# A change to a kernel

A Trainium2 kernel in raw Bass. Each change is traced through the code before it is run; then its result is given, and at the end why.

## The inputs

From the reference program:

~~~python
D_MODEL = 1024
BATCH = 1
SEQ = 2048
DEPTH = 1
GRID_W = 64
CTX_LEN = 256
MIX_W = D_MODEL
HEAD_DIM = 64
GDN_W = MIX_W // 2
HGRN_W = MIX_W - GDN_W
GDN_HEADS = GDN_W // HEAD_DIM
HGRN_HEADS = HGRN_W // HEAD_DIM
CONV_W = 3
CHUNK = 64
D_FF = 4 * D_MODEL
N_MOD = 6
EPS = 1e-6
LB_FLOOR = 1e-30
IN_SIZES = (3 * GDN_W, GDN_W, 4 * GDN_HEADS, HGRN_W, HGRN_W, HGRN_W, HGRN_W, HGRN_W)
N_IN = 4 * GDN_W + 4 * GDN_HEADS + 5 * HGRN_W
kernel_name = 'hybrid_gdn_hgrn2_prefix_dit'
_drawn_inputs = setup_inputs
def setup_inputs(seed: int = 0) -> dict:
    key = jax.random.key(seed)
    ks = jax.random.split(key, 20)
    nrm = lambda k, shape, s: jax.random.normal(k, shape, jnp.float32) * s
    x = nrm(ks[0], (BATCH, SEQ, D_MODEL), 1.0)
    c = nrm(ks[1], (BATCH, D_MODEL), 1.0)
    ctx = nrm(ks[2], (BATCH, CTX_LEN, D_MODEL), 1.0)
    c_ctx = nrm(ks[3], (D_MODEL,), 1.0)
    w_mod = nrm(ks[4], (DEPTH, D_MODEL, N_MOD * D_MODEL), D_MODEL ** -0.5)
    b_mod = nrm(ks[5], (DEPTH, N_MOD * D_MODEL), 0.02)
    norm1_g = 1.0 + nrm(ks[6], (DEPTH, D_MODEL), 0.05)
    norm2_g = 1.0 + nrm(ks[7], (DEPTH, D_MODEL), 0.05)
    w_in = nrm(ks[8], (DEPTH, D_MODEL, N_IN), D_MODEL ** -0.5)
    conv_w = nrm(ks[9], (DEPTH, CONV_W, 3 * GDN_W), CONV_W ** -0.5)
    a_log = jnp.log(jax.random.uniform(ks[10], (DEPTH, 2, GDN_HEADS), jnp.float32, 1.0, 16.0))
    dt_bias = jnp.log(jnp.expm1(jax.random.uniform(ks[11], (DEPTH, 2, GDN_HEADS), jnp.float32, 1e-3, 1e-1)))
    gdn_norm_g = 1.0 + nrm(ks[12], (DEPTH, HEAD_DIM), 0.05)
    hgrn_norm_g = 1.0 + nrm(ks[13], (DEPTH, HEAD_DIM), 0.05)
    lb_logits = nrm(ks[14], (DEPTH, 2, HGRN_W), 0.5)
    w_out = nrm(ks[15], (DEPTH, MIX_W, D_MODEL), MIX_W ** -0.5)
    w_mlp1 = nrm(ks[16], (DEPTH, D_MODEL, D_FF), D_MODEL ** -0.5)
    w_mlp2 = nrm(ks[17], (DEPTH, D_FF, D_MODEL), D_FF ** -0.5)
    final_g = 1.0 + nrm(ks[18], (D_MODEL,), 0.05)
    return {'x': x, 'c': c, 'ctx': ctx, 'c_ctx': c_ctx, 'w_mod': w_mod, 'b_mod': b_mod,
            'norm1_g': norm1_g, 'norm2_g': norm2_g, 'w_in': w_in, 'conv_w': conv_w,
            'a_log': a_log, 'dt_bias': dt_bias, 'gdn_norm_g': gdn_norm_g, 'hgrn_norm_g': hgrn_norm_g,
            'lb_logits': lb_logits, 'w_out': w_out, 'w_mlp1': w_mlp1, 'w_mlp2': w_mlp2, 'final_g': final_g}
def setup_inputs(seed=0):
    import zlib
    import numpy as np
    out = dict(_drawn_inputs(seed))
    spreads = {}
    factors = {'ctx': 6.992, 'c_ctx': 5.646, 'gdn_norm_g': 3.738, 'hgrn_norm_g': 4.815}
    for name, (base, spread) in spreads.items():
        noise = np.random.default_rng([zlib.crc32(name.encode()), seed]).standard_normal(out[name].shape)
        drawn = base * np.exp(spread * noise) if base else spread * noise
        out[name] = __import__('jax').numpy.asarray(drawn.astype(out[name].dtype))
    for name, factor in factors.items():
        out[name] = (out[name] * factor).astype(out[name].dtype)
    return out
~~~

## The kernel

This version passes the check below. Parts that the changes do not touch are left out, as marked.

~~~python
from contextlib import ExitStack
import numpy as np
import concourse.bass as bass
from concourse import mybir
from concourse.alu_op_type import AluOpType as ALU
F32 = mybir.dt.float32
F32R = mybir.dt.float32r
I32 = mybir.dt.int32
ACT = mybir.ActivationFunctionType
AX_X = mybir.AxisListType.X
ds = bass.ds
P = 128
# ... lines 13 to 74 left out
def phase_front(nc, e):
# ... lines 76 to 79 left out
    with nc.cleanup_on_exit(), ExitStack() as ctx:
        def sb(n, s, dt=F32):
            return ctx.enter_context(nc.sbuf_tensor(n, s, dt))
        def sem(n):
            return nc.alloc_semaphore(name="n_" + n)
# ... lines 85 to 118 left out
        with nc.Block() as block:
# ... lines 120 to 158 left out
            def _(pe):
# ... lines 160 to 165 left out
                def turn(b, k):
                    g = 8 * b + k
                    if g >= 3:
                        pe.wait_ge(copied, g - 2)
                    for a in range(BLOCKS[b][0]):
                        if k == 0:
                            tile_in(pe, b, a)
                        last = nc.tensor.transpose(pt[:, g % 3, a * P:(a + 1) * P],
                                                   x_tile(b, a)[:, k // 4, k % 4 * P:(k % 4 + 1) * P], e.ident)
                    last.then_inc(turned, 1)
# ... lines 176 to 191 left out
                for k in range(3):
                    turn(0, k)
# ... lines 194 to 200 left out
                for k in range(3, KT):
                    turn(0, k)
                for b in range(1, 1 + NB):
                    turn(b, 0)
                    spread(b)
                    for k in range(1, KT):
                        turn(b, k)
            @block.scalar
            def _(act):
# ... lines 210 to 241 left out
                def copy(b, k):
# ... lines 243 to 246 left out
                    nc.scalar.activation(xt[:, g % RING, 0:n], pt[:, g % 3, 0:n], ACT.Copy).then_inc(copied, 1)
# ... lines 248 to 260 left out
                nc.scalar.activation(mrow[:, 0:2, :], mp[0:2, 0:2, :], ACT.Copy).then_inc(mrow_act, 1)
# ... lines 262 to 364 left out
def phase_project(nc, e):
    with ExitStack() as ctx:
        def sb(n, s, dt=F32):
            return ctx.enter_context(nc.sbuf_tensor(n, s, dt))
        def sem(n):
            return ctx.enter_context(nc.semaphore(n))
# ... lines 371 to 442 left out
        with nc.Block() as block:
# ... lines 444 to 583 left out
            def _(act):
                def split(q, n_in, groups, m=P):
# ... lines 586 to 588 left out
                    nc.scalar.activation(whi[:, q, :, 0:m], raw[:, q, :, 0:m], ACT.Copy).then_inc(w_hi, 1)
                act.wait_ge(w_in[0], 16)
                nc.scalar.activation(whi[:, 0].rearrange("p k (q r) -> p k q r", q=4),
                                     raw[:, 0, :, 0:AB_W].unsqueeze(2).to_broadcast([P, KT, 4, AB_W]), ACT.Copy).then_inc(w_hi, 1)
# ... lines 593 to 610 left out
                def begin(m, j):
# ... lines 612 to 618 left out
                    nc.scalar.activation(yrow[m % 2][:, at:at + w], pg[:, bank, 0:w], ACT.Copy, scale=tap(m, 1)).then_inc(begun, 1)
# ... lines 620 to 663 left out
                def one_kind(kind, col, has, b):
                    bl = blocks_of(has)
                    n = len(bl)
                    with act.Fori(0, TILES // 2) as i:
                        for u in range(2):
# ... lines 669 to 673 left out
                            for j, (bank, w, at, _, lat) in enumerate(bl):
# ... lines 675 to 691 left out
                                f = {"ga": ACT.Silu, "hq": ACT.Silu, "hv": ACT.Copy}.get(kind, ACT.Sigmoid)
# ... lines 693 to 777 left out
                                c0 = 4 * (kind == "hfb")
                                dve.tensor_copy(par[:, 0:1], e.onemlb[:, ds(tile + c0, 1)])
                                dve.tensor_copy(par[:, 1:2], e.lbf[:, ds(tile + c0, 1)]).then_inc(par_ready, 1)
                                dve.wait_ge(par_ready, i * 2 + (b.par + u + 1))
                                dve.wait_ge(act_y, i * 10 + (b.acty + 5 * u + 5))
                                dve.tensor_scalar(yrow[u][:, :], yrow[u][:, :], par[:, 0:1], par[:, 1:2], ALU.mult, ALU.add).then_inc(mul_done, 1)
                                dve.tensor_scalar(srow[:, :], srow[:, :], par[:, 0:1], None, ALU.mult).then_inc(mul_done, 1)
                                dve.wait_ge(mul_done, i * 4 + (b.mul + 2 * u + 2))
                                dve.sem_inc(y_ready[u], 1)
                            if kind == "hq":
                                dve.wait_ge(act_y, i * 8 + (b.acty + 4 * u + 4))
                                dve.tensor_scalar(yrow[u][:, 0:SEQ], yrow[u][:, 0:SEQ], float(HD) ** -0.5, None, ALU.mult).then_inc(mul_done, 1)
                                dve.wait_ge(mul_done, i * 2 + (b.mul + u + 1))
                                dve.sem_inc(y_ready[u], 1)
                walk(one_kind)
                dve.wait_ge(m_sums, MC)
                dve.tensor_tensor(e.mod[:, 16:48], modps, e.cols[:, V_BMOD + 16:V_BMOD + 48], ALU.add).then_inc(m_part, 1)
                dve.wait_ge(m_part, MC * (2 * KT - 1) + 1)
                dve.scalar_tensor_tensor(e.gain[:, 16:24], e.mod[:, 32:40], 1.0, e.cols[:, V_G2:V_G2 + 8], ALU.add, ALU.mult)
Q_GAM, Q_CN, Q_BETA, Q_KDEC, Q_EG, Q_EGO, Q_REST = range(7)
def at(i, n0, per, c):
    return n0 * per + c if i is None else i * per + (n0 * per + c)
def phase_gdn(nc, e):
    with nc.cleanup_on_exit(), ExitStack() as ctx:
        def sb(n, s, dt=F32):
            return ctx.enter_context(nc.sbuf_tensor(n, s, dt))
        def sem(n):
            return nc.alloc_semaphore(name=n)
        W = [2, PAIRS, CH]
        msk = sb("g_msk", [P, K_PAIR + 1 - K_INCL, P])
        rows = sb("g_rows", [72, 8, P])
        colq = sb("g_colq", [P, 7, NCH, 2, PAIRS])
        glq = sb("g_glq", [P, NCH, 2 * PAIRS])
        kqa, kqvb = sb("g_kqa", [P, 2, 2, PAIRS, CH]), sb("g_kqvb", [P, 2, 3, PAIRS, CH])
        grow = sb("g_grow", [P, *W])
        cola, colb, glb = sb("g_cola", [P, 3, 2, PAIRS]), sb("g_colb", [P, 3, 2, PAIRS]), sb("g_glb", [P, 2, PAIRS])
        dd, ee, ei, c1, c1e, c2 = (sb("g_" + n, [P, *W]) for n in ("dd", "ee", "ei", "c1", "c1e", "c2"))
        nn, nn2, tt, tt2, ttb, am, amb = (sb("g_" + n, [P, *W]) for n in ("nn", "nn2", "tt", "tt2", "ttb", "am", "amb"))
        txs, txs2 = sb("g_txs", [P, 2, *W]), sb("g_txs2", [P, 2, *W])
        kd, vt, z, vn, o1, o, s, s1 = (sb("g_" + n, [P, *W]) for n in ("kd", "vt", "z", "vn", "o1", "o", "s", "s1"))
        carry = sb("g_carry", [1, 8])
        pa, pc, pb, pd = (ctx.enter_context(nc.psum_tensor("g_p" + n, [P, 2, *W], F32)) for n in "acbd")
        const_in, rows_in, turned, prep, prep_a = (sem("g_" + n) for n in ("const", "rows_in", "turned", "prep", "prep_a"))
        kqa_in, kqvb_in, grow_in, o_out, go = (sem("g_" + n) for n in ("kqa_in", "kqvb_in", "grow_in", "oout", "go"))
        kkq_done, kv_turned, ks_done, qs_done = sem("g_kkq"), sem("g_kv"), sem("g_ks"), sem("g_qs")
        tz_done, kdvn_done, amvn_done = sem("g_tz"), sem("g_kdvn"), sem("g_amvn")
        tx_done, pa_done, pred_done = sem("g_tx"), sem("g_pa"), sem("g_pred")
        tx2_done, pa2_done, pred2_done = sem("g_tx2"), sem("g_pa2"), sem("g_pred2")
        tx_ready, tx2_ready = sem("g_txr"), sem("g_txr2")
        nn_ready, tt_half, tt_init, am_ready, kd_ready = sem("g_nn"), sem("g_tth"), sem("g_tti"), sem("g_am"), sem("g_kd")
        nn2_ready, tt2_ready, ttb_ready, amb_ready = sem("g_nn2"), sem("g_tt2"), sem("g_ttb"), sem("g_amb")
        z_half, z_ready, o1_ready, o_ready, s_ready = sem("g_zh"), sem("g_z"), sem("g_o1"), sem("g_o"), sem("g_s")
        vt_ready, vn_ready, exp_ready, s1_ready = sem("g_vt"), sem("g_vn"), sem("g_exp"), sem("g_s1")
        cola_ready, d_ready, abs_ready, c_half, c_ready = sem("g_cola"), sem("g_d"), sem("g_abs"), sem("g_ch"), sem("g_c")
        c1e_ready, ei_ready, colb_ready = sem("g_c1e"), sem("g_ei"), sem("g_colb")
        def slot(k):
            return msk[:, k - K_INCL, :]
        def wide(k):
            return slot(k).rearrange("p (g t) -> p g t", g=2).unsqueeze(2).to_broadcast([P, *W])
        def heads_first(t):
            return t.rearrange("p g (w y) t -> p y (g w) t", y=2)
        def blocks(k):
            return msk[:, k - K_INCL:k - K_INCL + 2, :].rearrange("p (o k) (w t) -> p o (k w) t", o=1, t=CH).to_broadcast([P, *W])
        def col(t):
            return t.unsqueeze(3).to_broadcast([P, *W])
        def halves(h):
            return slice(h * HD, (h + 1) * HD)
        def sources_first(t):
            return t.rearrange("p g (k b) t -> p k g b t", k=2)
        def steps(eng, first, body):
            first()
            body(None, 0, True, False, True)
            with eng.Fori(0, NCH - 2) as i:
                body(i, 1, True, True, True)
            body(None, NCH - 1, True, True, False)
            body(None, NCH, False, True, False)
        def chunks(i, n):
            if i is None:
                return n, NCH + CCH - 1 - n
            return i + n, i * (-1) + (NCH + CCH - 1 - n)
        with nc.Block() as block:
            @block.sync
            def _(sp):
                prime(sp, o_out)
                def load_rows(i, n):
                    for g in range(2):
                        v = e.sgam[g][ds(chunks(i, n)[g], 1)].rearrange("c (a h) t -> h c a t", h=2)
                        for h in range(2):
                            sp.dma_start(grow[h * HD:(h + 1) * HD, g:g + 1],
                                         v[h].unsqueeze(0).to_broadcast([HD, 1, PAIRS, CH])).then_inc(grow_in, 16)
                def load_kqa(i, n):
                    for g in range(2):
                        src = e.skqv[:, ds(chunks(i, n)[g], 1), 0:2 * PAIRS]
                        sp.dma_start(kqa[:, g].rearrange("p (c j) a t -> p c (j a t)", c=1),
                                     src.rearrange("p c j t -> p c (j t)")).then_inc(kqa_in, 16)
                def load_kqvb(i, n):
                    for g in range(2):
                        src = e.skqv[:, ds(chunks(i, n)[g], 1)]
# ... lines 876 to 908 left out
            def _(pe):
# ... lines 910 to 926 left out
                def turn(out, x, swap=0):
                    for g in range(2):
                        for w in range(2):
                            for b in range(2):
                                for y in range(2):
                                    last = nc.tensor.matmul(out(halves(y ^ swap & w), b, 2 * g + w), x(halves(b), g, 2 * w + y),
                                                            e.ident[halves(b), halves(b)], start=True, stop=True)
                    return last
# ... lines 935 to 960 left out
                def tile(t):
                    return lambda r, g, a: t[r, g, a, :]
                def side(t, w):
                    return lambda r, g, a: t[r, g, w, a, :]
                def chan(t, j):
                    return lambda r, g, a: t[r, g, j, a, :]
                def by_head(t, k):
                    return lambda r, g, a: t[r, a % 2, k, 2 * g + a // 2, :]
                def of_state(r, g, a):
                    return s[r, a % 2 ^ a // 2, 2 * g + a // 2, :]
                def first():
                    pe.wait_ge(rows_in, 16 * 8)
                    for j in range(8):
                        last = nc.tensor.transpose(
                            (pa, pc)[j // 4][:, 0].rearrange("p w a t -> p (w a t)")[:, 72 * (j % 4):72 * (j % 4) + 72],
                            rows[:, j, :], e.ident[0:72, 0:72])
                    last.then_inc(turned, 1)
                    pe.wait_ge(prep, 4)
                    pe.wait_ge(const_in, 16)
                    tot = pa[:, 1].rearrange("p w a t -> p (w a t)")
                    for d in range(2):
                        nc.tensor.matmul(tot[:, 144 * d:144 * d + 144], slot(K_SEL + d), colq[:, Q_GAM, :, d, :], start=True, stop=True)
                    nc.tensor.matmul(pc[:, 1].rearrange("p w a t -> p (w a t)")[:, 0:288], slot(K_PAIR),
                                     colq[:, Q_BETA], start=True, stop=True)
                    for d in range(2):
                        for h in range(2):
                            n = 2 * d + h
                            for b in range(2):
                                last = nc.tensor.matmul(
                                    pb[halves(b), 0].rearrange("p w a t -> p (w a t)")[:, 72 * n:72 * n + 72],
                                    slot(K_LAST + d)[:, halves(h)], colq[:, Q_GAM, :, d, b::2], start=True, stop=True)
                    last.then_inc(turned, 1)
                    pe.wait_ge(prep, 5)
                    pe.wait_ge(prep_a, 1)
                def body(i, n, a, c, pre):
                    m = n - 1
                    def gram():
                        pe.wait_ge(kqa_in, at(i, n, 32, 32))
                        if c:
                            pe.wait_ge(tx_ready, at(i, n, 3, 0))
                        pe.sem_inc(go, 1)
                        to_tokens(side(pa, 0), chan(kqa, 0), chan(kqa, 0))
                        to_tokens(side(pa, 1), chan(kqa, 0), chan(kqa, 1)).then_inc(kkq_done, 1)
                    def product(l):
                        if l == 0:
                            pe.wait_ge(tt_init, at(i, n, 1, 1))
                            pe.wait_ge(am_ready, at(i, n, 1, 1))
                        else:
                            pe.wait_ge(pred_done, at(i, n, 2, l))
                        pe.sem_inc(go, 1)
                        turn(side(pa, 1), tile(tt))
                        to_channels(side(pa, 0), tile(nn), tile(tt)).then_inc(tx_done, 1)
                    def grown(l):
                        pe.wait_ge(tx_ready, at(i, n, 3, l + 1))
                        pe.sem_inc(go, 1)
                        to_tokens(side(pa, 0), by_head(txs, 1), by_head(txs, 0)).then_inc(pa_done, 1)
                    def late_product(l):
                        pe.wait_ge(pred2_done, at(i, m, 3, l - 2))
                        pe.wait_ge(nn2_ready, at(i, m, 1, 1))
                        pe.sem_inc(go, 1)
                        turn(side(pc, 1), tile(tt2))
                        to_channels(side(pc, 0), tile(nn2), tile(tt2)).then_inc(tx2_done, 1)
                    def late_grown(l):
                        t = txs if l == 2 else txs2
                        if l == 2:
                            pe.wait_ge(tx_ready, at(i, m, 3, 3))
                            if i is not None or m:
                                pe.wait_ge(pred2_done, at(i, m, 3, 0))
                        else:
                            pe.wait_ge(tx2_ready, at(i, m, 2, l - 2))
                        pe.sem_inc(go, 1)
                        to_tokens(side(pc, 0), by_head(t, 1), by_head(t, 0)).then_inc(pa2_done, 1)
                    def kv():
                        pe.wait_ge(kqvb_in, at(i, m, 32, 32))
                        pe.wait_ge(s_ready, at(i, m, 1, 1))
                        pe.sem_inc(go, 1)
                        turn(side(pd, 0), chan(kqvb, 0), 1)
                        turn(side(pd, 1), chan(kqvb, 2)).then_inc(kv_turned, 1)
                    def ks():
                        pe.wait_ge(o_ready, at(i, m, 1, 1))
                        pe.sem_inc(go, 1)
                        to_tokens(side(pb, 0), chan(kqvb, 0), of_state).then_inc(ks_done, 1)
                    def qs():
                        pe.wait_ge(vt_ready, at(i, m, 1, 1))
                        pe.sem_inc(go, 1)
                        to_tokens(side(pd, 0), chan(kqvb, 1), of_state, False).then_inc(qs_done, 1)
                    def tz():
                        pe.wait_ge(pred2_done, at(i, m, 3, 3))
                        pe.wait_ge(z_ready, at(i, m, 1, 1))
                        pe.sem_inc(go, 1)
                        across(side(pb, 1), tile(ttb), tile(z)).then_inc(tz_done, 1)
                    def kdvn():
                        pe.wait_ge(vn_ready, at(i, m, 1, 1))
                        pe.wait_ge(o1_ready, at(i, m, 1, 1))
                        pe.sem_inc(go, 1)
                        keyed(side(pd, 1), tile(kd), tile(vn)).then_inc(kdvn_done, 1)
                    def amvn():
                        pe.wait_ge(amb_ready, at(i, m, 1, 1))
                        pe.sem_inc(go, 1)
                        back(side(pb, 0), tile(amb), tile(vn)).then_inc(amvn_done, 1)
                    if a:
                        gram()
                    if c:
                        kv()
                        late_grown(2)
                        late_product(3)
                    if a:
                        product(0)
                    if c:
# ... lines 1070 to 1074 left out
                        late_product(4)
                        qs()
                    if a:
                        product(1)
                    if c:
                        late_grown(4)
                    if a:
                        grown(1)
                    if c:
                        tz()
                    if a:
                        product(2)
                    if c:
                        kdvn()
                        amvn()
                steps(pe, first, body)
            @block.scalar
            def _(act):
                def distances(i, n):
                    act.wait_ge(d_ready, at(i, n, 1, 1))
                    nc.scalar.activation(dd[:, :, :, :], dd[:, :, :, :], ACT.Abs).then_inc(abs_ready, 1)
                def decays(i, n):
                    act.wait_ge(abs_ready, at(i, n, 1, 1))
                    if i is not None or n:
                        act.wait_ge(nn_ready, at(i, n, 1, 0))
                    nc.scalar.activation(ee[:, :, :, :], dd[:, :, :, :], ACT.Exp, scale=-1.0).then_inc(exp_ready, 1)
                def first():
                    act.wait_ge(prep, 5)
                    for d in range(2):
                        for h in range(2):
                            n = 2 * d + h
                            at_w = slice(2 * d + 1, 2 * d + 5, 3) if h else slice(2 * d, 2 * d + 6, 5)
                            src = pb[:, 0].rearrange("p w a t -> p (w a t)")[:, 72 * n:72 * n + 72].rearrange("p (c w) -> p c w", w=2)
                            last = nc.scalar.activation(glq[:, :, at_w], src[:, :, ::-1] if h else src, ACT.Exp)
                    last.then_inc(prep_a, 1)
                    distances(None, 0)
                    decays(None, 0)
                    nc.scalar.activation(colq[:, Q_EG], colq[:, Q_GAM], ACT.Exp)
                    nc.scalar.activation(colq[halves(0), Q_EGO], colq[halves(0), Q_GAM], ACT.Exp)
                    for w in range(2):
                        nc.scalar.activation(colq[halves(1), Q_EGO, :, :, 2 - 2 * w:4 - 2 * w],
                                             colq[halves(1), Q_GAM, :, :, 2 * w:2 * w + 2], ACT.Exp)
                        for h in range(2):
                            last = nc.scalar.activation(colq[halves(h ^ w), Q_KDEC, :, :, 2 * w:2 * w + 2],
                                                        colq[halves(h), Q_REST, :, :, 2 * w:2 * w + 2], ACT.Exp)
                    last.then_inc(prep_a, 1)
                def body(i, n, a, c, pre):
                    m = n - 1
                    def take(l):
                        act.wait_ge(tx_done, at(i, n, 3, l + 1))
                        nc.scalar.activation(txs[:, :, :, :, :], pa[:, :, :, :, :], ACT.Copy).then_inc(tx_ready, 1)
                    def late_take(l):
                        act.wait_ge(tx2_done, at(i, m, 2, l - 2))
                        nc.scalar.activation(txs2[:, :, :, :, :], pc[:, :, :, :, :], ACT.Copy).then_inc(tx2_ready, 1)
                    def keep_am():
                        act.wait_ge(am_ready, at(i, m, 1, 1))
                        if i is not None or m:
                            act.wait_ge(amvn_done, at(i, m, 1, 0))
                        nc.scalar.activation(amb[:, :, 0:2, :], am[:, :, 0:2, :], ACT.Copy)
                        nc.scalar.activation(amb[halves(1), :, 2:4, :], am[halves(0), :, 2:4, :], ACT.Copy)
                        nc.scalar.activation(amb[halves(0), :, 2:4, :], am[halves(1), :, 2:4, :], ACT.Copy).then_inc(amb_ready, 1)
                    def keep_inverse():
                        act.wait_ge(pred2_done, at(i, m, 3, 2))
                        if i is not None or m:
                            act.wait_ge(tz_done, at(i, m, 1, 0))
                        nc.scalar.activation(ttb[:, :, :, :], tt2[:, :, :, :], ACT.Copy).then_inc(ttb_ready, 1)
                    def hand_nn():
                        act.wait_ge(nn_ready, at(i, n, 1, 1))
                        if c:
                            act.wait_ge(tx2_done, at(i, m, 2, 2))
                        nc.scalar.activation(nn2[:, :, :, :], nn[:, :, :, :], ACT.Copy).then_inc(nn2_ready, 1)
                    def hand_tt():
                        act.wait_ge(pred_done, at(i, n, 2, 2))
                        nc.scalar.activation(tt2[:, :, :, :], tt[:, :, :, :], ACT.Copy).then_inc(tt2_ready, 1)
                    def vtake():
                        act.wait_ge(kd_ready, at(i, m, 1, 1))
                        nc.scalar.activation(heads_first(vt), pd[:, :, 1], ACT.Copy).then_inc(vt_ready, 1)
                    def vntake():
                        act.wait_ge(tz_done, at(i, m, 1, 1))
                        nc.scalar.activation(vn[:, :, :, :], pb[:, :, 1], ACT.Copy).then_inc(vn_ready, 1)
                    if c:
                        keep_am()
                        vtake()
                        late_take(3)
                    if a:
                        take(0)
                    if pre:
                        distances(i, n + 1)
                    if c:
                        keep_inverse()
                    if pre:
                        decays(i, n + 1)
                    if c:
                        late_take(4)
                    if a:
                        take(1)
                        hand_nn()
                    if c:
                        vntake()
                    if a:
                        hand_tt()
                        take(2)
                steps(act, first, body)
            @block.gpsimd
            def _(pool):
                def gaps(i, n):
                    nc.gpsimd.tensor_copy(cola[:, :, :, :].unsqueeze(2), colq[:, 0:3, ds(i + n if i is not None else n, 1)])\
                        .then_inc(cola_ready, 1)
                    pool.wait_ge(cola_ready, at(i, n, 1, 1))
                    pool.wait_ge(grow_in, at(i, n, 64, 64))
                    if i is not None or n:
                        pool.wait_ge(exp_ready, at(i, n, 1, 0))
                    nc.gpsimd.tensor_tensor(dd[:, :, :, :], grow[:, :, :, :], col(cola[:, Q_GAM]), ALU.subtract).then_inc(d_ready, 1)
                def seeds(i, n):
                    nc.gpsimd.tensor_tensor(c2[:, :, :, :], wide(K_EYE), col(cola[:, Q_BETA]), ALU.mult).then_inc(c_ready, 1)
                    nc.gpsimd.tensor_tensor(c1[:, :, :, :], wide(K_L1T), col(cola[:, Q_CN]), ALU.mult).then_inc(c_half, 1)
                    pool.wait_ge(c_half, at(i, n, 1, 1))
                    pool.wait_ge(exp_ready, at(i, n, 1, 1))
                    nc.gpsimd.tensor_tensor(c1e[:, :, :, :], c1[:, :, :, :], ee[:, :, :, :], ALU.mult).then_inc(c1e_ready, 1)
                    if i is not None or n:
                        pool.wait_ge(am_ready, at(i, n, 1, 0))
                    nc.gpsimd.tensor_tensor(ei[:, :, :, :], ee[:, :, :, :], wide(K_INCL), ALU.mult).then_inc(ei_ready, 1)
                def take_colb(i, n):
                    st = i + n if i is not None else n
                    nc.gpsimd.tensor_copy(colb[:, :, :, :].unsqueeze(2), colq[:, Q_KDEC:Q_REST, ds(st, 1)])
                    nc.gpsimd.tensor_copy(glb[:, :, :].rearrange("p g (o s) -> p o (g s)", o=1),
                                          glq[:, ds(st, 1)]).then_inc(colb_ready, 1)
                def first():
                    nc.gpsimd.memset(s[:, :, :, :], 0.0).then_inc(s_ready, 1)
                    pool.wait_ge(prep, 5)
                    pool.wait_ge(const_in, 16)
                    gaps(None, 0)
                    seeds(None, 0)
                    pool.wait_ge(prep_a, 2)
                def body(i, n, a, c, pre):
                    m = n - 1
                    if c:
                        pool.wait_ge(s_ready, at(i, m, 1, 1))
                        pool.wait_ge(colb_ready, at(i, m, 1, 1))
                        nc.gpsimd.tensor_tensor(s1[:, :, :, :], s[:, :, :, :], col(glb[:, :, :]), ALU.mult).then_inc(s1_ready, 1)
                    if a:
                        pool.wait_ge(tt_half, at(i, n, 1, 1))
                        pool.wait_ge(c_ready, at(i, n, 1, 1))
                        nc.gpsimd.tensor_tensor(tt[:, :, :, :], tt[:, :, :, :], c2[:, :, :, :], ALU.add).then_inc(tt_init, 1)
                    if pre:
                        pool.wait_ge(tt_init, at(i, n, 1, 1))
                        gaps(i, n + 1)
                        seeds(i, n + 1)
                    if a:
                        if c:
                            pool.wait_ge(o1_ready, at(i, m, 1, 1))
                            pool.wait_ge(s1_ready, at(i, m, 1, 1))
                        take_colb(i, n)
                steps(pool, first, body)
            @block.vector
            def _(dve):
                prime(dve, o_ready)
                def first():
                    dve.wait_ge(turned, 1)
                    for y, k in ((pa, Q_GAM), (pc, Q_BETA)):
                        v = y[:, 0].rearrange("p w a t -> p (w a t)")
                        for d in range(2):
                            src = v[:, 144 * d:144 * d + 144].rearrange("p (c a) -> p c a", a=PAIRS)
                            if d:
                                src = src[:, ::-1, :]
                            dve.tensor_copy(colq[:, k, :, d, :], src).then_inc(prep, 1)
                    dve.wait_ge(turned, 2)
                    dve.wait_ge(prep, 4)
                    tot = pa[:, 1].rearrange("p w a t -> p (w a t)")
                    for d in range(2):
                        near = tot[:, 144 * d:144 * d + 144].rearrange("p (c a) -> p c a", a=PAIRS)
                        dve.tensor_tensor(colq[:, Q_REST, :, d, :], near, colq[:, Q_GAM, :, d, :], ALU.subtract)
                    mate = pc[:, 1].rearrange("p w a t -> p (w a t)")[:, 0:288].rearrange("p (c d a) -> p c d a", d=2, a=PAIRS)
                    dve.tensor_tensor(colq[:, Q_CN], colq[:, Q_BETA], mate, ALU.mult).then_inc(prep, 1)
                def body(i, n, a, c, pre):
                    m = n - 1
                    def decay():
                        dve.wait_ge(exp_ready, at(i, n, 1, 1))
                        dve.wait_ge(kkq_done, at(i, n, 1, 1))
                        dve.wait_ge(c1e_ready, at(i, n, 1, 1))
                        if c:
                            dve.wait_ge(tt2_ready, at(i, n, 1, 0))
                        dve.tensor_tensor(heads_first(tt), pa[:, :, 0], heads_first(c1e), ALU.mult).then_inc(tt_half, 1)
                        if c:
                            dve.wait_ge(nn2_ready, at(i, n, 1, 0))
                        dve.tensor_tensor(heads_first(nn), pa[:, :, 0], heads_first(ee), ALU.mult).then_inc(nn_ready, 1)
                    def attend():
                        dve.wait_ge(ei_ready, at(i, n, 1, 1))
                        if c:
                            dve.wait_ge(amb_ready, at(i, n, 1, 0))
                        dve.tensor_tensor(heads_first(am), pa[:, :, 1], heads_first(ei), ALU.mult).then_inc(am_ready, 1)
                    def grow_block(l):
                        dve.wait_ge(pa_done, at(i, n, 2, l + 1))
                        dve.memset(carry[:, l:l + 1], 0.0)
                        dve.copy_predicated(heads_first(tt), blocks(K_LV + 2 * l).bitcast(I32), pa[:, :, 0]).then_inc(pred_done, 1)
                    def late_block(l):
                        dve.wait_ge(pa2_done, at(i, m, 3, l - 1))
                        t = tt2
                        if l == 2:
                            dve.wait_ge(tt2_ready, at(i, m, 1, 1))
                        if l == 4:
                            dve.wait_ge(ttb_ready, at(i, m, 1, 1))
                            t = ttb
                        dve.memset(carry[:, l:l + 1], 0.0)
                        dve.copy_predicated(heads_first(t), blocks(K_LV + 2 * l).bitcast(I32), pc[:, :, 0]).then_inc(pred2_done, 1)
                    def keys():
                        dve.wait_ge(kv_turned, at(i, m, 1, 1))
                        dve.wait_ge(colb_ready, at(i, m, 1, 1))
                        dve.tensor_tensor(heads_first(kd), pd[:, :, 0], heads_first(col(colb[:, Q_KDEC - 3])), ALU.mult).then_inc(kd_ready, 1)
                    def residual():
                        dve.wait_ge(ks_done, at(i, m, 1, 1))
                        dve.tensor_tensor(heads_first(z), pb[:, :, 0], heads_first(col(colb[:, Q_EG - 3])), ALU.mult).then_inc(z_half, 1)
                    def residual_end():
                        dve.wait_ge(z_half, at(i, m, 1, 1))
                        dve.wait_ge(vt_ready, at(i, m, 1, 1))
                        dve.tensor_tensor(z[:, :, :, :], z[:, :, :, :], vt[:, :, :, :], ALU.subtract).then_inc(z_ready, 1)
                    def carried():
                        dve.wait_ge(qs_done, at(i, m, 1, 1))
                        dve.tensor_tensor(heads_first(o1), pd[:, :, 0], heads_first(col(colb[:, Q_EGO - 3])), ALU.mult).then_inc(o1_ready, 1)
                    def state():
                        dve.wait_ge(kdvn_done, at(i, m, 1, 1))
                        dve.wait_ge(s1_ready, at(i, m, 1, 1))
                        dve.tensor_tensor(s[:, :, :, :], s1[:, :, :, :], pd[:, :, 1], ALU.add).then_inc(s_ready, 1)
                    def output():
                        dve.wait_ge(amvn_done, at(i, m, 1, 1))
                        dve.wait_ge(o1_ready, at(i, m, 1, 1))
                        dve.wait_ge(o_out, at(i, m, 32, 1))
                        dve.tensor_tensor(sources_first(o), sources_first(o1), pb[:, :, 0].rearrange("p k (g b) t -> p k g b t", g=2), ALU.add).then_inc(o_ready, 1)
                    if a:
                        decay()
                    if c:
                        late_block(2)
# ... lines 1307 to 1326 left out
def phase_hgrn_context(nc, e):
    with ExitStack() as ctx:
        def sb(n, s, dt=F32):
            return ctx.enter_context(nc.sbuf_tensor(n, s, dt))
        def sem(n):
            return ctx.enter_context(nc.semaphore(n))
# ... lines 1333 to 1339 left out
        with nc.Block() as block:
# ... lines 1341 to 1392 left out
            def _(act):
                act.wait_ge(vturned, 1)
                nc.scalar.activation(vt[:, :, :].rearrange("p (b a) t -> p b (a t)", b=2), ps[:, 0:2, :], ACT.Copy).then_inc(vcopied, 1)
                act.wait_ge(turned, 1)
                nc.scalar.activation(kt[:, :, :].rearrange("p (b a) t -> p b (a t)", b=4), ps[:, 0:4, :], ACT.Copy).then_inc(copied, 1)
def phase_hgrn_chunks(nc, e):
    with nc.cleanup_on_exit(), ExitStack() as ctx:
        def sb(n, s, dt=F32):
            return ctx.enter_context(nc.sbuf_tensor(n, s, dt))
        def sem(n):
            return nc.alloc_semaphore(name=n)
# ... lines 1404 to 1409 left out
        W = [HEADS, C2]
# ... lines 1411 to 1418 left out
        pf, pb = (ctx.enter_context(nc.psum_tensor(f"b_p{n}", [P, 2, HEADS, HD], F32)) for n in "fb")
        px = ctx.enter_context(nc.psum_tensor("b_px", [P, 2, HEADS, HD], F32))
        py = ctx.enter_context(nc.psum_tensor("b_py", [P, PAIRS, C2], F32))
# ... lines 1422 to 1431 left out
        def at(i, j, per, c):
            return j * per + c if i is None else i * (2 * per) + (j * per + c)
# ... lines 1434 to 1469 left out
        with nc.Block() as block:
# ... lines 1471 to 1726 left out
            def _(act):
                lo, hi = slice(0, HD), slice(HD, P)
                def keys(g, i, m):
                    act.wait_ge(k_in[g][m % 2], got(i, m, 32))
                    nc.scalar.activation(km[g][m % 2][lo], ks[g][m % 2][lo], ACT.Copy)
                    nc.scalar.activation(km[g][m % 2][hi], ks[g][m % 2][hi, :, ::-1], ACT.Copy).then_inc(km_first[g], 1)
                def head(g, i, m):
                    p = m % 2
                    act.wait_ge(v_turned[g], at(i, m, 1, 1))
                    nc.scalar.activation(vt[g][p][:, :, :], py[:, :, :], ACT.Copy).then_inc(vt_ready[g], 1)
                    act.wait_ge(seed[g], at(i, m, 1, 1))
                    nc.scalar.activation(am[g][p][:, :, :], px[:, 0, :, :], ACT.Copy).then_inc(a_seed[g], 1)
                def level(g, i, m, l):
                    p = m % 2
                    act.wait_ge(k_up[g], at(i, m, L2, l + 1))
                    nc.scalar.activation(half(km[g][p][hi], l, 1), half(ks[g][p][hi, :, ::-1], l, 1), ACT.Copy).then_inc(km_up[g], 1)
                    if l == L2 - 1:
                        act.wait_ge(level_done[g], at(i, m, L2, L2))
                        nc.scalar.activation(ax[g][p][:, :, :], pf[:, g], ACT.Copy).then_inc(a_last[g], 1)
                def tail(g, i, m):
# ... lines 1747 to 1752 left out
                    nc.scalar.activation(qdr[g][hi], qp[g][p][hi, :, ::-1], ACT.Copy).then_inc(qdr_ready[g], 1)
# ... lines 1754 to 1758 left out
                    nc.scalar.activation(kdt[:, :, :, :].rearrange("p h x d -> p x h d"), px[:, :, :, :], ACT.Copy).then_inc(kt_ready[g], 1)
                    act.wait_ge(qdr_ready[g], at(i, m, 1, 1))
                    act.dma_start(e.sqd[HD:P, :, ds(tok, C2)], qdr[g][hi]).then_inc(stored[g], 16)
                def outputs(g, i, m):
                    act.wait_ge(o_full[g], at(i, m, 1, 1))
                    out = (2 * m + g) * C2 if i is None else i * (4 * C2) + (2 * m + g) * C2
                    nc.scalar.activation(e.oi[:, :, ds(out, C2)].rearrange("p a (x t) -> p x a t", x=2),
                                         px[:, :, 0:PAIRS, :], ACT.Copy).then_inc(o_taken[g], 1)
# ... lines 1767 to 1908 left out
def phase_hgrn_states(nc, e):
    NS = NC2 + NL2
    with ExitStack() as ctx:
        def sb(n, s, dt=F32):
            return ctx.enter_context(nc.sbuf_tensor("s_" + n, s, dt))
        def sem(n):
            return ctx.enter_context(nc.semaphore("s_" + n))
# ... lines 1916 to 1923 left out
        G, at = TB // CH, nc.sbuf_base
# ... lines 1925 to 1933 left out
        with nc.Block() as block:
# ... lines 1935 to 2007 left out
            def _(act):
                def order(h):
# ... lines 2010 to 2012 left out
                    nc.scalar.activation(st[0:HD, h % 4], e.delta[0:HD, 1:1 + NL2, h, :], ACT.Copy).then_inc(ordered, 1)
                    nc.scalar.activation(st[HD:P, h % 4], e.delta[HD:P, 1:1 + NL2, h, :][:, ::-1], ACT.Copy).then_inc(ordered, 1)
# ... lines 2015 to 2024 left out
                nc.scalar.activation(gs[0:HD, 1:1 + NL2, :], e.gtot[0:HD, 1:1 + NL2, :], ACT.Copy).then_inc(decays, 1)
                nc.scalar.activation(gs[HD:P, 1, :], e.gtot[HD:P, 0, :], ACT.Copy).then_inc(decays, 1)
                nc.scalar.activation(gs[HD:P, 2:1 + NL2, :], e.gtot[HD:P, 3:NS, :][:, ::-1], ACT.Copy).then_inc(decays, 1)
# ... lines 2028 to 2128 left out
def phase_merge(nc, e):
    G = TB // CH
    with ExitStack() as ctx:
        def sb(n, s, dt=F32):
            return ctx.enter_context(nc.sbuf_tensor(n, s, dt))
        def sem(n):
            return ctx.enter_context(nc.semaphore(n))
# ... lines 2136 to 2155 left out
        with nc.Block() as block:
# ... lines 2157 to 2202 left out
            def _(act):
# ... lines 2204 to 2214 left out
                def w_high(kk):
                    act.wait_ge(wo_joined, 4 * kk + 4)
                    nc.scalar.activation(t_hi[:, :, kk, :], lo32[:, :, kk, :], ACT.Copy).then_inc(wo_hi, 1)
                act.wait_ge(rows_turned, 1)
                nc.scalar.activation(mrow[:, :], pt[0:32, 1, 0, 0:P], ACT.Copy).then_inc(rows_ready, 1)
# ... lines 2220 to 2309 left out
def phase_out(nc, e):
    FC = FF // D
    with ExitStack() as ctx:
        def sb(n, s, dt=F32):
            return ctx.enter_context(nc.sbuf_tensor("o_" + n, s, dt))
        def sem(n):
            return ctx.enter_context(nc.semaphore("o_" + n))
# ... lines 2317 to 2325 left out
        bank = ctx.enter_context(nc.psum_tensor("o_pg", [P, 4, TB], F32))
# ... lines 2327 to 2391 left out
        with nc.Block() as block:
# ... lines 2393 to 2571 left out
            def _(pe):
# ... lines 2573 to 2603 left out
                def turn(i):
                    pe.wait_ge(scaled, 2 * (i + 1))
                    if i:
                        pe.wait_ge(h_taken, 8 * i)
                    for k in range(KT):
                        for m in range(2):
                            to, tile = pt[:, k // 2, (k % 2 * 2 + m) * P:(k % 2 * 2 + m + 1) * P], x_tile(i)[:, m, k * P:(k + 1) * P]
                            if i < M1 - 2:
                                last = nc.tensor.transpose(to, tile, e.ident)
                            else:
                                last = nc.tensor.matmul(to, tile, diag[:, m, :], start=True, stop=True)
                    last.then_inc(turned, 1)
                for i in range(N + 1):
                    for q in range(7):
                        if i < N:
                            multiply(i, q)
                        if q == 4 and 0 <= i - 1 < M1:
                            turn(i - 1)
            @block.scalar
            def _(act):
                def s_high(i, q):
# ... lines 2625 to 2630 left out
                    nc.scalar.activation(s_hi[:, q], operand(i, q), ACT.Copy).then_inc(s_hi_ready, 1)
                def t_high(s, q):
                    act.wait_ge(t_in[q], 16 * s)
                    nc.scalar.activation(t_hi[:, q], lo32[:, q], ACT.Copy).then_inc(t_hi_ready, 1)
                def take_p1(i):
# ... lines 2636 to 2639 left out
                    nc.scalar.activation(part[:, 0], bank[:, BX, :], ACT.Copy).then_inc(p1_ready, 1)
# ... lines 2641 to 2681 left out
                def scale(i):
                    act.wait_ge(inv, i + 1)
                    if i >= M1 - 2:
                        act.wait_ge(turned, i)
                        for m in range(2):
                            nc.scalar.activation(diag[:, m, :], e.ident, ACT.Copy, scale=rs[:, m:m + 1]).then_inc(scaled, 1)
                        return
                    act.wait_ge(x1_out[i % 2], 16 * (i // 2 + 1))
                    for m in range(2):
                        t = x_tile(i)[:, m, :]
                        nc.scalar.activation(t, t, ACT.Copy, scale=rs[:, m:m + 1]).then_inc(scaled, 1)
# ... lines 2693 to 2831 left out
def program(nc, a):
# ... lines 2833 to 2838 left out
    with ExitStack() as ctx:
        def dram(n, s):
            return nc.dram_tensor("scr_" + n, s, F32, kind="Internal").ap()
        def sb(n, s, dt=F32):
            return ctx.enter_context(nc.sbuf_tensor(n, s, dt))
# ... lines 2844 to 2893 left out
~~~

## The check

Each version is built for the chip and then run in the instruction-level simulator with its race detector on. The run must end, and the outputs must be finite and agree with the reference within bounds. A version can fail by a data race, a semaphore race, a deadlock, NaN or inf, wrong values, a read of memory that it has not written, or a refusal by the build. The simulator fills memory that was never written with NaN and refuses most reads of bytes that still belong to an earlier tile.

## Change 1, to the kernel above

~~~diff
--- before.py
+++ after.py
@@ -824,6 +824,7 @@
         tx_done, pa_done, pred_done = sem("g_tx"), sem("g_pa"), sem("g_pred")
         tx2_done, pa2_done, pred2_done = sem("g_tx2"), sem("g_pa2"), sem("g_pred2")
         tx_ready, tx2_ready = sem("g_txr"), sem("g_txr2")
+        tt_turned, tt2_turned = sem("g_ttt"), sem("g_ttt2")
         nn_ready, tt_half, tt_init, am_ready, kd_ready = sem("g_nn"), sem("g_tth"), sem("g_tti"), sem("g_am"), sem("g_kd")
         nn2_ready, tt2_ready, ttb_ready, amb_ready = sem("g_nn2"), sem("g_tt2"), sem("g_ttb"), sem("g_amb")
         z_half, z_ready, o1_ready, o_ready, s_ready = sem("g_zh"), sem("g_z"), sem("g_o1"), sem("g_o"), sem("g_s")
@@ -1008,7 +1009,7 @@
                         else:
                             pe.wait_ge(pred_done, at(i, n, 2, l))
                         pe.sem_inc(go, 1)
-                        turn(side(pa, 1), tile(tt))
+                        turn(side(pa, 1), tile(tt)).then_inc(tt_turned, 1)
                         to_channels(side(pa, 0), tile(nn), tile(tt)).then_inc(tx_done, 1)
                     def grown(l):
                         pe.wait_ge(tx_ready, at(i, n, 3, l + 1))
@@ -1018,7 +1019,7 @@
                         pe.wait_ge(pred2_done, at(i, m, 3, l - 2))
                         pe.wait_ge(nn2_ready, at(i, m, 1, 1))
                         pe.sem_inc(go, 1)
-                        turn(side(pc, 1), tile(tt2))
+                        turn(side(pc, 1), tile(tt2)).then_inc(tt2_turned, 1)
                         to_channels(side(pc, 0), tile(nn2), tile(tt2)).then_inc(tx2_done, 1)
                     def late_grown(l):
                         t = txs if l == 2 else txs2
@@ -1121,11 +1122,15 @@
                 def body(i, n, a, c, pre):
                     m = n - 1
                     def take(l):
+                        act.wait_ge(tt_turned, at(i, n, 3, l + 1))
+                        nc.scalar.activation(txs[:, :, 1], pa[:, :, 1], ACT.Copy)
                         act.wait_ge(tx_done, at(i, n, 3, l + 1))
-                        nc.scalar.activation(txs[:, :, :, :, :], pa[:, :, :, :, :], ACT.Copy).then_inc(tx_ready, 1)
+                        nc.scalar.activation(txs[:, :, 0], pa[:, :, 0], ACT.Copy).then_inc(tx_ready, 1)
                     def late_take(l):
+                        act.wait_ge(tt2_turned, at(i, m, 2, l - 2))
+                        nc.scalar.activation(txs2[:, :, 1], pc[:, :, 1], ACT.Copy)
                         act.wait_ge(tx2_done, at(i, m, 2, l - 2))
-                        nc.scalar.activation(txs2[:, :, :, :, :], pc[:, :, :, :, :], ACT.Copy).then_inc(tx2_ready, 1)
+                        nc.scalar.activation(txs2[:, :, 0], pc[:, :, 0], ACT.Copy).then_inc(tx2_ready, 1)
                     def keep_am():
                         act.wait_ge(am_ready, at(i, m, 1, 1))
                         if i is not None or m:
~~~

### Trace

1. The hunks, in order.
 - Hunk 1 allocates two semaphores, `tt_turned` ("g_ttt") and `tt2_turned` ("g_ttt2").
 - Hunk 2, in `product(l)`, puts `.then_inc(tt_turned, 1)` on the last matmul of `turn(side(pa, 1), tile(tt))`.
 - Hunk 3, in `late_product(l)`, does the same for `side(pc, 1)` with `tt2_turned`.
 - Hunk 4 splits `take` into a copy of `pa[:, :, 1]` to `txs[:, :, 1]` after `tt_turned`, and a copy of `pa[:, :, 0]` after `tx_done` that increments `tx_ready`. `late_take` is split the same way over `pc`, `txs2`, `tt2_turned`, `tx2_done` and `tx2_ready`.

2. Semaphores and names. `sem` here is `nc.alloc_semaphore`, under `nc.cleanup_on_exit()`. Neither "g_ttt" nor "g_ttt2" appears among the printed names of this phase. `turn` ends with `return last`, so `.then_inc` has an instruction to sit on, and the last of its 16 matmuls carries it. The names hold.

3. Counts of `tt_turned`. `product` runs for l = 0, 1, 2 in each body with `a`, so there are three increments per n. `take(l)` waits for `at(i, n, 3, l + 1)`.
 - n=0: 1, 2, 3.
 - n=1 (i=0, n0=1): 4, 5, 6.
 - i=10: 3*10+3+1 = 34 for l=0, and ten bodies after n=1 the sum before it is 33.
 - n = NCH-1: 3(NCH-1)+1 to 3(NCH-1)+3, all produced; the body at NCH has `a` False and neither side acts.
 
 The counts agree and only PE increments.

4. Counts of `tt2_turned`. `late_product(3)` and `late_product(4)` give two per m. `late_take(l)` waits for `at(i, m, 2, l - 2)`, which is 1 and 2 for m=0, and 3 and 4 for m=1. In the loop m = n-1 = 0 with i from 0, so i=5 gives 11 and 12 after 10 increments. At the last body m = NCH-1 gives 2(NCH-1)+1 and +2. These agree too.

5. Can the new waits deadlock? Each new wait is met by a matmul that PE issues before the one with `tx_done` or `tx2_done`, with no wait between them in the printed lines. ACT already waited for the later one at the same place, so no new cycle can form.

6. Operand legality. `pa[:, :, 1]` and `txs[:, :, 1]` are both [P, 2, 4, 64] (GDN_HEADS is 8, so PAIRS is 4; CH is 64) in fp32. ScalarE may read PSUM and write SBUF. The two halves together cover the former whole copy, so coverage is unchanged.

7. Does the early write of `txs[:, :, 1]` run over a reader? `txs` is read by `grown(0)`, `grown(1)` and, a step later, `late_grown(2)`. At n=1, `late_grown(2)` is issued by PE before `product(0)`, whose `turn` raises `tt_turned` to 4. The TensorE page of the Trainium skill states that matmuls complete in program order, so the readers are done. Within one n, `product(l)` for l=1 waits on `pred_done`, which follows `pa_done` of `grown(l-1)`. For `txs2`, the readers are `late_grown(3)` and `late_grown(4)`, both on PE ahead of the next `turn` into `pc`. This one is ordered.

8. Does the first activation, which has no increment, finish before its consumers go on? `tx_ready` sits on the next ACT instruction. The Trainium skill describes the ScalarE queue as strict FIFO, and that `tx_ready` increment comes on completion of the second copy. `keep_am` has the same shape, though that alone proves nothing. The remaining question is what PE does while the first copy runs.

9. Bank layout of `pa`. `pa` is [P, 2, 2, 4, 64] fp32: 2*2*4*64*4 = 4096 bytes per partition, two banks of 2048. Four such tensors (`pa`, `pc`, `pb`, `pd`) fill all 8 banks, so each starts on a bank boundary. Dim 1 has a stride of 2*4*64*4 = 2048 bytes and chooses the bank. Dim 2, the side, has a stride of 1024 bytes and lies inside the bank. `side(t, w)` is `t[r, g, w, a, :]`, so:
 - side 0 with g=0: bank 0, bytes 0 to 1023; with g=1: bank 1, bytes 0 to 1023.
 - side 1 with g=0: bank 0, bytes 1024 to 2047; with g=1: bank 1, bytes 1024 to 2047.
 
 The sides do not have a bank each; both banks hold both sides.

10. Run `product(0)` at n=0. PE waits for `tt_init` ≥ 1 and `am_ready` ≥ 1, then issues the 16 matmuls of `turn(side(pa, 1), tile(tt))`. The last raises `tt_turned` to 1. Directly behind come the matmuls of `to_channels(side(pa, 0), tile(nn), tile(tt))`, the last of which raises `tx_done` to 1. No wait stands between the two calls. ACT passes `wait_ge(tt_turned, 1)` and reads `pa[:, :, 1]`: all 128 partitions, both banks. The body of `to_channels` is left out, but every output of `side(pa, 0)` lies in one of these two banks and in some quadrant that the read covers.

11. Could anything hold PE back until that copy is over? Its first signal after it is `tx_ready`, on the second activation, and that waits for `tx_done`, which needs all of `to_channels`. Nothing orders the first copy against the writes of `to_channels`. The bytes are disjoint, but the PSUM page gives the rule by bank × quadrant: a TensorE write and a ScalarE read of the same one at the same time raise `PSUM_COLLISION`, with disjoint columns measured too, and the reader mostly gets wrong data.

12. Did the earlier code respect this? There `take` waited for `tx_done` before touching `pa`. `kdvn` waits for `o1_ready` before writing `side(pd, 1)`, although `o1` is read from side 0: ordering by bank. The split gives that up.

13. `late_take`. `pc` has the same shape. After `turn(side(pc, 1), tile(tt2))`, PE goes straight to `to_channels(side(pc, 0), ...)` while ACT reads `pc[:, :, 1]` in the same two banks. It is a second instance, for l=3 and l=4 of every chunk. At l=3 ACT may arrive late after `vtake`, but the order is not enforced.

14. Weighing. Counts, names, shapes, and reuse of `txs` and `txs2` hold, and there is no deadlock. The first fault is in `take(0)` at n=0: ScalarE reads both banks of `pa` while TensorE writes side 0 of the same banks, with no semaphore between. ACT has little else there and would normally be waiting at `tt_turned`, so the overlap is likely on the first trip, and it is unordered on every schedule. Wrong values would only come after it. The forecast is a data race by PSUM bank conflict.

Verdict before the run: it fails with a data race (chance of passing: 5 in 100).

### Result

The version failed with a data race.

~~~text
PsumBankConflict: PSUM bank conflict (core 0): Activation READ(g_pa) and the earlier PE WRITE(g_pa) both use PSUM bank 0, partitions 0-31, and nothing orders them: the earlier instruction is PE instruction #4516 and engine Activation is only synchronized with PE instructions through #4503.
Prior Instruction I-7086 :  PE Matmult out=[dt.float32@g_pa_set+192:[[1024, 64], [1, 64]]] in=[dt.float32@g_tt_set+384:[[512, 64], [1, 64]], dt.float32@g_nn_set+384:[[512, 64], [1, 64]]] start_tensor_calc=True stop_tensor_calc=True tile_size=(64, 64) tile_position=(0, 0) 
Current Instruction I-8357 : ACT Activation wait:S[g_ttt]>=1 out=[dt.float32@g_txs_set+256:[[1024, 128], [512, 2], [1, 256]]] in=[dt.float32@g_pa_set+256:[[1024, 128], [512, 2], [1, 256]], 0, 1, 0] func=ActivationFunctionType.Copy 
~~~

## Why change 1 failed

Another version passed the same check. Against the failing version (the hunks that bear on the fault; 2 others are left out):

~~~diff
--- before.py
+++ after.py
@@ -824,7 +824,6 @@
         tx_done, pa_done, pred_done = sem("g_tx"), sem("g_pa"), sem("g_pred")
         tx2_done, pa2_done, pred2_done = sem("g_tx2"), sem("g_pa2"), sem("g_pred2")
         tx_ready, tx2_ready = sem("g_txr"), sem("g_txr2")
-        tt_turned, tt2_turned = sem("g_ttt"), sem("g_ttt2")
         nn_ready, tt_half, tt_init, am_ready, kd_ready = sem("g_nn"), sem("g_tth"), sem("g_tti"), sem("g_am"), sem("g_kd")
         nn2_ready, tt2_ready, ttb_ready, amb_ready = sem("g_nn2"), sem("g_tt2"), sem("g_ttb"), sem("g_amb")
         z_half, z_ready, o1_ready, o_ready, s_ready = sem("g_zh"), sem("g_z"), sem("g_o1"), sem("g_o"), sem("g_s")
@@ -1009,7 +1008,7 @@
                         else:
                             pe.wait_ge(pred_done, at(i, n, 2, l))
                         pe.sem_inc(go, 1)
-                        turn(side(pa, 1), tile(tt)).then_inc(tt_turned, 1)
+                        turn(side(pa, 1), tile(tt))
                         to_channels(side(pa, 0), tile(nn), tile(tt)).then_inc(tx_done, 1)
                     def grown(l):
                         pe.wait_ge(tx_ready, at(i, n, 3, l + 1))
@@ -1019,7 +1018,7 @@
                         pe.wait_ge(pred2_done, at(i, m, 3, l - 2))
                         pe.wait_ge(nn2_ready, at(i, m, 1, 1))
                         pe.sem_inc(go, 1)
-                        turn(side(pc, 1), tile(tt2)).then_inc(tt2_turned, 1)
+                        turn(side(pc, 1), tile(tt2))
                         to_channels(side(pc, 0), tile(nn2), tile(tt2)).then_inc(tx2_done, 1)
                     def late_grown(l):
                         t = txs if l == 2 else txs2
@@ -1122,15 +1121,11 @@
                 def body(i, n, a, c, pre):
                     m = n - 1
                     def take(l):
-                        act.wait_ge(tt_turned, at(i, n, 3, l + 1))
-                        nc.scalar.activation(txs[:, :, 1], pa[:, :, 1], ACT.Copy)
                         act.wait_ge(tx_done, at(i, n, 3, l + 1))
-                        nc.scalar.activation(txs[:, :, 0], pa[:, :, 0], ACT.Copy).then_inc(tx_ready, 1)
+                        nc.scalar.activation(txs[:, :, :, :, :], pa[:, :, :, :, :], ACT.Copy).then_inc(tx_ready, 1)
                     def late_take(l):
-                        act.wait_ge(tt2_turned, at(i, m, 2, l - 2))
-                        nc.scalar.activation(txs2[:, :, 1], pc[:, :, 1], ACT.Copy)
                         act.wait_ge(tx2_done, at(i, m, 2, l - 2))
-                        nc.scalar.activation(txs2[:, :, 0], pc[:, :, 0], ACT.Copy).then_inc(tx2_ready, 1)
+                        nc.scalar.activation(txs2[:, :, :, :, :], pc[:, :, :, :, :], ACT.Copy).then_inc(tx2_ready, 1)
                     def keep_am():
                         act.wait_ge(am_ready, at(i, m, 1, 1))
                         if i is not None or m:
~~~

In `product(0)` PE issues `turn(side(pa, 1), tile(tt)).then_inc(tt_turned, 1)` and, with no wait between, the matmuls of `to_channels(side(pa, 0), ...)`. In `take(0)` ACT passes `act.wait_ge(tt_turned, ...)` at 1 and reads `pa[:, :, 1]`.

`pa` is [P, 2, 2, 4, 64] in fp32. The message gives element step 512 for dim 1, that is 2048 bytes, one bank. The side offset is 256 elements, or 1024 bytes, so both sides lie in each bank. The named write starts at element 192 and the read at 256: different bytes, both in bank 0, partitions 0-31. ACT is synchronized with PE only through #4503 (likely the last matmul of `turn`), and the write is #4516.

The deciding rule, in the PSUM page and the message, goes by bank and quadrant, not by address. The repair takes away the early wait and the early read, leaving one copy of all of `pa` after `tx_done`. PE issues nothing into `pa` after that until it has waited for `tx_ready`. This is a cure; the unused increments go too.

A chip would be harmed whenever the two overlap: the page measured TensorE write with ScalarE read at disjoint columns as `PSUM_COLLISION`, with mostly wrong data read. This kernel was not run on one.

The trace in hindsight. The forecast was right. Steps 9 to 11 decided it. Recounted: 2·2·4·64·4 = 4096 bytes, two banks; side stride 1024 bytes, inside a bank.

Step 7 rested on left-out lines: the calls `grown(0)` and `late_grown(3)` are not printed. Step 14's "the overlap is likely on the first trip" is a guess about timing; the message shows only that nothing orders the pair.

The result confirms the bank layout and the missing order in `pa`. The second instance, `late_take` reading `pc[:, :, 1]` during `to_channels(side(pc, 0), ...)`, was not run; the passing version does not have it, since its only copy there follows `tx2_done`. The result does not test the reuse of `txs` and `txs2`.

To carry over. When a PSUM copy is split so that one part starts on an earlier matmul's semaphore, compute from the strides which banks each part spans, and check that no later matmul, still unordered with the copy, writes the same bank and quadrant, even at other columns.
